# A change to a kernel

A Trainium2 kernel in raw Bass. Each change is traced through the code before it is run; then its result is given, and at the end why.

## The inputs

From the reference program:

~~~python
D_MODEL = 1024
BATCH = 1
SEQ = 256
DEPTH = 2
HEAD_DIM = 64
EPS = 1e-6
N_BRANCH = 3
CONV_WIDTH = D_MODEL
CONV_KERNEL = 31
RET_HEADS = 4
RET_QK_DIM = D_MODEL // RET_HEADS
RET_V_DIM = 2 * RET_QK_DIM
RET_CHUNK = 128
RET_THETA = 10000.0
ATTN_HEADS = D_MODEL // HEAD_DIM
ATTN_KV_HEADS = 4
ATTN_WINDOW = 128
ATTN_BLOCK = 128
ROPE_THETA = 500000.0
ROPE_DIM = HEAD_DIM // 4
IN_SPLITS = (
    2 * CONV_WIDTH,
    CONV_WIDTH,
    RET_HEADS * RET_QK_DIM,
    RET_HEADS * RET_QK_DIM,
    RET_HEADS * RET_V_DIM,
    RET_HEADS * RET_V_DIM,
    ATTN_HEADS * HEAD_DIM,
    ATTN_KV_HEADS * HEAD_DIM,
    ATTN_KV_HEADS * HEAD_DIM,
    ATTN_HEADS * HEAD_DIM,
    N_BRANCH * D_MODEL,
)
IN_WIDTH = sum(IN_SPLITS)
D_MIX = D_MODEL
N_Q_HEADS = 8
N_KV_HEADS = 2
GQA_GROUP = N_Q_HEADS // N_KV_HEADS
D_ATTN = N_Q_HEADS * HEAD_DIM
D_KV = N_KV_HEADS * HEAD_DIM
WINDOW = 128
ATT_BLOCK = 128
N_BUCKETS = 32
MAX_DISTANCE = 128
D_CONV = D_MIX // 4
CONV_WIDTH_2 = 3
def setup_inputs(seed=0):
    out = dict(first_inputs(seed))
    for name, value in second_inputs(seed + 1).items():
        if name != "x":
            out[name + "_2"] = value
    return out
def setup_inputs(seed=0):
    import zlib
    import numpy as np
    out = dict(_drawn_inputs(seed))
    spreads = {}
    factors = {'conv_b': 4.766,
     'conv_ln_g': 7.603,
     'conv_ln_b': 8.0,
     'q_norm_g': 8.0,
     'k_norm_g': 8.0,
     'attn_sink': 8.0,
     'norm1_g_2': 6.029,
     'norm2_g_2': 8.0,
     'q_norm_g_2': 8.0,
     'k_norm_g_2': 8.0,
     'attn_sink_2': 22.073,
     'sgu_b_2': 8.0,
     'out_norm_g_2': 6.944}
    for name, (base, spread) in spreads.items():
        noise = np.random.default_rng([zlib.crc32(name.encode()), seed]).standard_normal(out[name].shape)
        drawn = base * np.exp(spread * noise) if base else spread * noise
        out[name] = __import__('jax').numpy.asarray(drawn.astype(out[name].dtype))
    for name, factor in factors.items():
        out[name] = (out[name] * factor).astype(out[name].dtype)
    return out
~~~

## The kernel

This version passes the check below. Parts that the changes do not touch are left out, as marked.

~~~python
import numpy as np
from contextlib import ExitStack
import concourse.bass as bass
from concourse import mybir
F32 = mybir.dt.float32
F32R = mybir.dt.float32r
U32 = mybir.dt.uint32
ACT = mybir.ActivationFunctionType
ALU = mybir.AluOpType
AX = mybir.AxisListType
P = 128
DEPTH = 2
# ... lines 13 to 123 left out
class Steps:
# ... lines 125 to 130 left out
    def wait(self, n=None):
        self.engine.wait_ge(self.sem, self.n if n is None else n)
# ... lines 133 to 135 left out
def arena(nc, base):
    at = [base]
    def place(name, shape, dtype=F32, offset=None):
# ... lines 139 to 141 left out
        if offset is None:
# ... lines 143 to 165 left out
def first_layer(nc, env, l, inp):
# ... lines 167 to 217 left out
    with ExitStack() as cx:
# ... lines 219 to 225 left out
        S = {n: cx.enter_context(nc.semaphore("f_" + n)) for n in names}
# ... lines 227 to 249 left out
        with nc.Block() as block:
# ... lines 251 to 271 left out
            def _(pe):
# ... lines 273 to 292 left out
                for s in steps:
# ... lines 294 to 307 left out
                    elif kind == "A":
# ... lines 309 to 317 left out
                        for v in range(s["nu"]):
# ... lines 319 to 322 left out
                            for t in range(NT):
                                for k in range(4):
                                    kt = (4 * v + k) % KT
                                    ts_ = slice(t * P, (t + 1) * P)
# ... lines 327 to 359 left out
                    elif name == "attn_start":
                        def scores(p):
                            if p:
                                pe.wait_ge(S["s_masked"], p)
                            for hh in range(2):
                                r = slice(64 * hh, 64 * hh + 64)
# ... lines 366 to 435 left out
            def _(act):
                converted = [0]
                def heads(upto):
                    while converted[0] <= min(upto, U1 - 1):
# ... lines 440 to 443 left out
                        nc.scalar.activation(w_hi[:, u % NW, :], raw[:, u % NRAW, :], ACT.Copy).then_inc(S["hi_ready"], 1)
                        converted[0] += 1
                def half_tanh(n):
# ... lines 447 to 449 left out
                    nc.scalar.activation(tmp[:, q % 4, :], psA[:, n % 4, :], ACT.Tanh, scale=0.5).then_inc(S["tanh_ready"], 1)
                def cast_heads(first, dst, banks):
                    for b in range(banks):
                        act.wait_ge(S["small_ready"], first + b + 1)
                        nc.scalar.activation(dst[:, 2 * b:2 * b + 2, :], psS[:, (first + b) % 4, :].rearrange("p (a n) -> p a n", a=2),
                                             ACT.Copy, scale=0.5).then_inc(S["act_hi"], 1)
# ... lines 456 to 461 left out
                for kt in range(KT):
                    act.wait_ge(S["small_ready"], small["norm"] + kt // 2 + 1)
                    nc.scalar.activation(h_hi[:, kt, :], psS[:, (small["norm"] + kt // 2) % 4, (kt % 2) * T:(kt % 2 + 1) * T],
                                         ACT.Copy, scale=par["norm_g"][:, kt:kt + 1]).then_inc(S["h_hi_ready"], 1)
                asq = 0
                for s in steps:
# ... lines 468 to 487 left out
                    elif name in ("g0", "g1", "g2"):
                        for t in range(NT):
                            act.wait_ge(S["acc_read"], n + t + 1)
                            g = tg[:, t, j * CH:(j + 1) * CH]
                            nc.scalar.activation(g, g, ACT.Tanh, scale=0.5).then_inc(S["g_t"], 1)
# ... lines 493 to 497 left out
                    elif name == "conv_scale":
# ... lines 499 to 501 left out
                        nc.scalar.activation(tmpx8, cy[:, :, :], ACT.Tanh, scale=0.5).then_inc(S["conv_t"], 1)
                        act.wait_ge(S["conv_p"], 1)
                        nc.scalar.activation(a_hi[:, :, :], cy[:, :, :], ACT.Copy, scale=0.25).then_inc(S["act_hi"], 1)
                    elif name in ("tq", "tk"):
                        m = small[f"tq{j}" if name == "tq" else "tk"]
                        dst = qT if name == "tq" else kT
                        for b in range(2):
# ... lines 509 to 511 left out
                            nc.scalar.activation(dst[:, k:k + 2, :].rearrange("p a n -> p (a n)"), psS[:, (m + b) % 4, :], ACT.Copy).then_inc(S["small_read"], 1)
                    elif name == "rv":
                        act.wait_ge(S["unit_done"], s["u"] + s["nu"])
                        act.wait_ge(S["act_lo"], 1)
                        for t in range(NT):
                            act.wait_ge(S["acc_read"], n + t)
                            nc.scalar.activation(rv[:, t, j * CH:(j + 1) * CH], psA[:, (n + t) % 4, :], ACT.Copy).then_inc(S["acc_read"], 1)
                    elif name == "attn_start":
                        def exps(p):
                            act.wait_ge(S["s_negmax"], p + 1)
                            for i in range(4):
                                row = sm[:, p % 2, i * T:(i + 1) * T]
                                c = 4 * p + i
                                ins = nc.scalar.activation(row, row, ACT.Exp, bias=NMX[:, c:c + 1], accum_out=SUM[:, c:c + 1])
# ... lines 526 to 532 left out
                    elif name == "attn_probs":
# ... lines 534 to 536 left out
                        for hh in range(2):
                            nc.scalar.activation(pt[:, hh, :], psS[:, 2 + hh, :], ACT.Copy).then_inc(S["pt_read"], 1)
# ... lines 539 to 555 left out
            def _(pool):
                own = Steps(pool, S["pool_step"])
                def rstd(dst, src, width, scale, done):
                    own.link(nc.gpsimd.tensor_scalar(dst, src, scale, EPS, ALU.mult, ALU.add))
# ... lines 560 to 568 left out
                def modulation(u):
# ... lines 570 to 575 left out
                    by_c = env["c_act"][:, :].rearrange("p (k n) -> p k n", n=1).to_broadcast([P, KT, 256])
# ... lines 577 to 595 left out
            def _(dve):
# ... lines 597 to 654 left out
                bc8 = lambda ap: ap.rearrange("p (o n) -> p o n", o=1).to_broadcast([P, KT, T])
                def rotate_heads(x, t, heads_):
                    cos = con["cosa"][:, 8 * t:8 * t + 8].rearrange("p (a b n) -> p a b n", a=1, b=1).to_broadcast([P, heads_, 2, 8])
                    sin = con["sina"][:, 8 * t:8 * t + 8].rearrange("p (a b n) -> p a b n", a=1, b=1).to_broadcast([P, heads_, 2, 8])
# ... lines 659 to 667 left out
                for s in steps:
# ... lines 669 to 689 left out
                    elif name in ("aq", "akv"):
# ... lines 691 to 696 left out
                        for t in range(NT):
                            i = asq - NT + t
                            gain = (par["qg"] if nh == 8 else par["kg"]).rearrange("p (h n) -> p h n", h=1).to_broadcast([P, nh, 64])
# ... lines 700 to 706 left out
                            r = ARS[:, 8 * i:8 * i + nh].rearrange("p (h n) -> p h n", n=1).to_broadcast([P, nh, 64])
# ... lines 708 to 716 left out
                    elif name in ("rq", "rk"):
                        dst = rqT if name == "rq" else rkT
                        cos = con["cosr"].rearrange("p (a n) -> p a n", a=1).to_broadcast([P, 2, T])
                        sin = con["sinr"].rearrange("p (a n) -> p a n", a=1).to_broadcast([P, 2, T])
# ... lines 721 to 774 left out
                    elif name == "attn_start":
                        def masked(p):
# ... lines 777 to 779 left out
                            mask = con["mask"].rearrange("p (a n) -> p a n", a=1).to_broadcast([P, 2, CH])
# ... lines 781 to 785 left out
                            ns = NSINK[:, 2 * p:2 * p + 2].rearrange("p (h t) -> p h t", t=1).to_broadcast([P, 2, NT])
# ... lines 787 to 791 left out
                    elif name == "attn_values":
                        c = slice(4 * j, 4 * j + 4)
# ... lines 794 to 868 left out
NE = 128
# ... lines 870 to 896 left out
def prepare(nc, env, inp):
# ... lines 898 to 904 left out
    with ExitStack() as cx:
        psb = cx.enter_context(nc.psum_tensor("p_psb", [P, H2, CH], F32))
        names = "in_c in_rel x_copied c_tanh_ready c_sum c_ready neg_row bias_mm bias_rows bias_out".split()
        S = {n: cx.enter_context(nc.semaphore("p_" + n)) for n in names}
        with nc.Block() as block:
# ... lines 910 to 916 left out
            def _(act):
                act.dma_start(c_in[:, :], inp["c"]).then_inc(S["in_c"], 16)
                act.wait_ge(S["in_c"], 16)
                nc.scalar.activation(c_tanh[:, :], c_in[:, :], ACT.Tanh, scale=0.5).then_inc(S["c_tanh_ready"], 1)
# ... lines 921 to 927 left out
            def _(pe):
                pe.wait_ge(S["in_rel"], 32)
                pe.wait_ge(S["neg_row"], 1)
                for h in range(H2):
                    last = nc.tensor.matmul(psb[:, h, 0:BIAS_N], rel[0:33, h:h + 1].to_broadcast([33, P]), pick[0:33, :], start=True, stop=True)
# ... lines 933 to 944 left out
def second_mixer(nc, env, l, inp):
# ... lines 946 to 994 left out
    with ExitStack() as cx:
# ... lines 996 to 1002 left out
        S = {n: cx.enter_context(nc.semaphore("s_" + n)) for n in names}
# ... lines 1004 to 1012 left out
        with nc.Block() as block:
# ... lines 1014 to 1041 left out
            def _(pe):
# ... lines 1043 to 1063 left out
                for s in steps:
# ... lines 1065 to 1098 left out
                    elif name == "mix":
# ... lines 1100 to 1118 left out
                        def scores(p):
                            if p:
                                pe.wait_ge(S["s_masked"], 2 * p)
                            for hh in range(2):
                                r = slice(64 * hh, 64 * hh + 64)
# ... lines 1124 to 1127 left out
                        for p in range(4):
# ... lines 1129 to 1140 left out
                            v = slice((p // 2) * 64, (p // 2) * 64 + 64)
# ... lines 1142 to 1149 left out
                        for c in range(KT):
                            last = nc.tensor.matmul(psS[:, c // 4, (c % 4) * P:(c % 4 + 1) * P], G1[:, c:c + 1].to_broadcast([P, P]), ident[:, :],
# ... lines 1152 to 1164 left out
            def _(act):
                converted = [0]
                def heads(upto):
                    while converted[0] <= min(upto, U2 - 1):
# ... lines 1169 to 1172 left out
                        nc.scalar.activation(w_hi[:, u % NW, :], raw[:, u % NRAW, :], ACT.Copy).then_inc(S["hi_ready"], 1)
                        converted[0] += 1
                def h_heads(first, gain, shift):
                    for kt in range(KT):
                        act.wait_ge(S["small_ready"], first + kt // 2 + 1)
                        nc.scalar.activation(h_hi[:, kt, :], psS[:, (first + kt // 2) % 4, (kt % 2) * T:(kt % 2 + 1) * T], ACT.Identity,
                                             scale=gain[:, kt:kt + 1], bias=shift[:, kt:kt + 1]).then_inc(S["h_hi_ready"], 1)
# ... lines 1180 to 1187 left out
                for s in steps:
# ... lines 1189 to 1197 left out
                    elif name == "mix":
# ... lines 1199 to 1204 left out
                        def exps(p):
                            act.wait_ge(S["s_negmax"], p + 1)
                            for t in range(NT):
                                for hh in range(2):
                                    row = sm[:, p % 2, hh * 384:hh * 384 + P] if t == 0 else sm[:, p % 2, hh * 384 + P:hh * 384 + 384]
                                    c = 4 * p + 2 * t + hh
                                    ins = nc.scalar.activation(row, row, ACT.Exp, bias=NMX[:, c:c + 1], accum_out=SUM[:, c:c + 1])
                            ins.then_inc(S["s_exp"], 1)
                            for hh in range(2):
                                c = slice(4 * p + hh, 4 * p + hh + 3, 2)
# ... lines 1215 to 1217 left out
                        for p in range(4):
# ... lines 1219 to 1223 left out
                            for hh in range(2):
                                nc.scalar.activation(pt[:, hh, :], psS[:, 2 + hh, 0:384], ACT.Copy).then_inc(S["pt_read"], 1)
                        act.wait_ge(S["c_n"], 1)
                        for k in range(2):
                            nc.scalar.activation(a_hi[:, 4 + k, :], cy[:, k, :], ACT.Copy, scale=par["gain"][:, 4 + k:5 + k]).then_inc(S["a_hi_ready"], 1)
# ... lines 1229 to 1234 left out
                        for i in range(3):
                            act.wait_ge(S["small_ready"], small["tm"] + i + 1)
                            for kk in range(2):
                                kt = (0, 2, 6)[i] + kk
                                nc.scalar.activation(a_hi[:, kt, :], psS[:, (small["tm"] + i) % 4, kk * T:(kk + 1) * T], ACT.Copy,
                                                     scale=par["gain"][:, kt:kt + 1]).then_inc(S["a_hi_ready"], 1)
# ... lines 1241 to 1247 left out
            def _(pool):
                own = Steps(pool, S["pool_step"])
                def rstd(dst, src, width, scale, done):
                    own.link(nc.gpsimd.tensor_scalar(dst, src, scale, EPS, ALU.mult, ALU.add))
# ... lines 1252 to 1272 left out
            def _(dve):
# ... lines 1274 to 1313 left out
                V.tensor_tensor(sgw[:, :, :], sgw[:, :, :], caus[:, :].rearrange("p (a n) -> p a n", a=1).to_broadcast([P, 4, P]),
# ... lines 1315 to 1317 left out
                for s in steps:
# ... lines 1319 to 1323 left out
                    if name in ("q", "kvsu"):
# ... lines 1325 to 1331 left out
                        for t in range(NT):
                            i = i0 + t
                            gain = (par["qg"] if nh == 8 else par["kg"]).rearrange("p (h n) -> p h n", h=1).to_broadcast([P, nh, 64])
# ... lines 1335 to 1342 left out
                            r = ARS[:, at[i]:at[i] + nh].rearrange("p (h n) -> p h n", n=1).to_broadcast([P, nh, 64])
# ... lines 1344 to 1351 left out
                    elif name == "sv":
# ... lines 1353 to 1355 left out
                        V.tensor_tensor(sv[:, :, :].rearrange("p t (g n) -> p (t g) n", n=64), x,
                                        GSS.rearrange("p (g n) -> p g n", n=1).to_broadcast([P, 8, 64]), ALU.subtract).then_inc(S["acc_read"], 1)
# ... lines 1358 to 1377 left out
                    elif name == "mix":
# ... lines 1379 to 1389 left out
                        V.tensor_tensor(x, x, GRS.rearrange("p (g n) -> p g n", n=1).to_broadcast([P, 8, 64]), ALU.mult).then_inc(S["g_vn"], 1)
                        dve.wait_ge(S["c_sd"], 1)
                        own.link(V.reciprocal(rt[:, :], rt[:, :]))
                        V.tensor_tensor(cy[:, :, :], cy[:, :, :], rt[:, :].rearrange("p (a n) -> p a n", a=1).to_broadcast([P, 2, T]), ALU.mult).then_inc(S["c_n"], 1)
                        dve.wait_ge(S["g_mm"], 1)
                        mixed = psA[:, n_gate % 4, :].rearrange("p (t n) -> p t n", t=NT)
                        for g in range(4):
                            c = slice(g * 64, (g + 1) * 64)
                            ins = V.scalar_tensor_tensor(ys[:, :, c], mixed[:, :, c], par["sgu_b"][:, g:g + 1], su[:, :, c], ALU.add, ALU.mult)
                            ins.then_inc(S["acc_read"], 1) if g == 3 else own.step(ins)
                        def masked(p):
# ... lines 1401 to 1411 left out
                            ns = NSINK[:, 2 * p:2 * p + 2].rearrange("p (t h) -> p t h", t=1).to_broadcast([P, NT, 2])
                            V.tensor_tensor(nm2, nm2, ns, ALU.min).then_inc(S["s_negmax"], 1)
                        masked(0)
                        for p in range(4):
                            if p < 3:
                                masked(p + 1)
                            c = slice(4 * p, 4 * p + 4)
# ... lines 1419 to 1423 left out
                            r = RDEN[:, c].rearrange("p (t h n) -> p t h n", t=NT, n=1).to_broadcast([P, NT, 2, 64])
# ... lines 1425 to 1445 left out
                    elif name == "out":
                        for t in range(NT):
                            c = slice(j * CH, (j + 1) * CH)
# ... lines 1449 to 1457 left out
PQ = 16
ND = PQ + NE
NU = ND + NE
FIRST = 56
STAGED = 11
GROUP = 4
GROUPS = T // GROUP
HOTS = 3
RING = 3
BY_POOL = PQ + FIRST + STAGED + RING
def staged_after(g):
    n = (g + 1) * STAGED // GROUPS
    return PQ + FIRST + n - 1 if n > g * STAGED // GROUPS else None
def peer(nc, env, l, inp):
    x_dram = env["xd"]
    pb = arena(nc, env["base"])
    h_hi, h_lo, mod = env["h_hi"], env["h_lo"], env["mod"]
    i1T, i2T, gT = (pb("e_" + n, [P, T]) for n in ("i1T", "i2T", "gT"))
    ident = pb("e_ident", [P, P])
    iota = pb("e_iota", [P, P])
    raw = pb("e_raw", [P, RING, D])
    hi = pb("e_hi", [P, RING, D], F32R)
    lo = pb("e_lo", [P, RING, D], F32R)
    B = pb("e_b", [P, STAGED, T])
    hot_at = pb.at[0]
    hot1 = pb("e_hot1", [P, HOTS, GROUP, NE])
    hot2 = pb("e_hot2", [P, HOTS, GROUP, NE])
    A_at = pb.at[0]
    A = pb("e_a", [P, NE, T])
    assert pb.at[0] <= nc.sbuf_usable_end, (pb.at[0], nc.sbuf_usable_end)
    gact = pb("e_gact", [P, 2, T], offset=hot_at)
    g_hi = pb("e_ghi", [P, 2, T], F32R, offset=hot_at + 2048)
    g_lo = pb("e_glo", [P, 2, T], F32R, offset=hot_at + 4096)
    Xr = pb("e_x", [P, NT, D], offset=A_at)
    prod = pb("e_prod", [P, NT, D], offset=A_at + 8192)
    gate = pb("e_gate", [P, D], offset=A_at + 16384)
    late = arena(nc, A_at + FIRST * T * 4)
    keys = late("e_keys", [P, 16, NE])
    qp = late("e_qp", [P, 2, 2, T])
    sc = late("e_sc", [P, 8, 4, NE])
    sc2 = late("e_sc2", [P, 4, NE])
    tv = late("e_tv", [P, 2, NT, 8, 16])
    ti = late("e_ti", [P, 2, NT, 8, 16], U32)
    tf = late("e_tf", [P, 2, NT, 8, 16])
    cand = late("e_cand", [P, NT, 256])
    cand2 = late("e_cand2", [P, NT, 256])
    bv = late("e_bv", [P, NT, 8, 16])
    bp = late("e_bp", [P, NT, 8, 16], U32)
    bx = late("e_bx", [P, 2, NT, 8, 16], U32)
    bf = late("e_bf", [P, 2, NT, 8, 16])
    hots = late("e_hots", [P, 4, 16, 16])
    iv = late("e_iv", [P, 3, NT, P])
    esum = late("e_esum", [P, 16])
    assert late.at[0] <= A_at + NE * T * 4
    with ExitStack() as cx:
        ps = cx.enter_context(nc.psum_tensor("e_ps", [P, 8, CH], F32))
        names = """in_const in_keys raw0 raw1 raw2 in_x out_x hi_ready lo_pool lo_dve unit_done psd_read score_mm sc_copied
            dve_step t_sub t_exp iv_ready picks_mm picks_copied hot1_ready hot2_ready gated w_mm w_read_dve w_read_act
            staged_mult weighted g_hi_ready g_lo_ready gate_mm gate_ready prod_done x_done""".split()
        S = {n: cx.enter_context(nc.semaphore("e_" + n)) for n in names}
        raw_in = [S["raw0"], S["raw1"], S["raw2"]]
        psD = lambda n: ps[:, n % 4, 0:T]
        psS = lambda i: ps[:, 4 + i % 2, :]
        psW = lambda g: ps[:, 4 + g % 4, :].rearrange("p (k n) -> p n k", k=GROUP)
        psY = lambda t, c: ps[:, 4 + 2 * t + c, :]
        def lo_wait(engine, i):
            if i < BY_POOL:
                engine.wait_ge(S["lo_pool"], i + 1)
            else:
                engine.wait_ge(S["lo_dve"], i + 1 - BY_POOL)
        with nc.Block() as block:
            @block.sync
            def _(sp):
                n1 = COFF["iota"][0]
                def load(i):
                    if i < ND:
                        src = inp["down"][bass.ds(l * ND + i, 1), :, :]
                    else:
                        src = inp["up"][bass.ds(l * NE + (i - ND), 1), :, :]
                    if i >= RING:
                        lo_wait(sp, i - RING)
                    sp.dma_start(raw[:, i % RING, :], src.rearrange("o p n -> p (o n)")).then_inc(raw_in[i % RING], 16)
                for i in range(RING):
                    load(i)
                sp.dma_start(keys[:, :, :].rearrange("p g t -> p (g t)"), inp["keys"][bass.ds(l, 1), :, :].rearrange("o p n -> p (o n)")).then_inc(S["in_keys"], 16)
                sp.dma_start(ident[:, :], inp["consts"][:, 0:P]).then_inc(S["in_const"], 16)
                sp.dma_start(iota[:, :], inp["consts"][:, n1:n1 + P]).then_inc(S["in_const"], 16)
                for i in range(RING, NU):
                    load(i)
                    if i == ND + 64:
                        sp.wait_ge(S["g_lo_ready"], 32)
                        sp.dma_start(Xr[:, :, :], x_dram).then_inc(S["in_x"], 16)
                sp.wait_ge(S["x_done"], 4)
                sp.dma_start(x_dram, Xr[:, :, :]).then_inc(S["out_x"], 16)
                sp.wait_ge(S["out_x"], 16)
            @block.gpsimd
            def _(pool):
                for i in range(BY_POOL):
# ... lines 1556 to 1561 stand in the diff
                    lo_wait(pe, n)
                    if n >= 4:
                        pe.wait_ge(S["psd_read"], n - 3)
                    r = n % RING
                    for kt in range(KT):
                        c = slice(kt * P, (kt + 1) * P)
                        for i, (w, h) in enumerate(fp32_pieces(hi[:, r, c], lo[:, r, c], h_hi[:, kt, :], h_lo[:, kt, :])):
                            last = nc.tensor.matmul(psD(n), w, h, start=kt == 0 and i == 0, stop=kt == KT - 1 and i == 2)
                    last.then_inc(S["unit_done"], 1)
                def scores(h):
                    pe.wait_ge(S["psd_read"], 2 * h + 2)
                    if h >= 2:
                        pe.wait_ge(S["sc_copied"], h - 1)
                    for t in range(NT):
                        for k in range(2):
                            last = nc.tensor.matmul(psS(h)[:, (2 * t + k) * NE:(2 * t + k + 1) * NE], qp[:, h % 2, k, t * P:(t + 1) * P],
                                                    keys[:, 2 * h + k, :], start=True, stop=True)
                    last.then_inc(S["score_mm"], 1)
                def gates(g):
                    pe.wait_ge(S["gated"], g + 1)
                    pe.wait_ge(S["hot2_ready"], g + 1)
                    if g >= 4:
                        pe.wait_ge(S["w_read_act"], g - 3)
                    for k in range(GROUP):
                        last = nc.tensor.matmul(ps[:, 4 + g % 4, k * NE:(k + 1) * NE], hot2[:, g % HOTS, k, :], hot1[:, g % HOTS, k, :],
                                                start=True, stop=True)
                    last.then_inc(S["w_mm"], 1)
                def up(x):
                    lo_wait(pe, ND + x)
                    pe.wait_ge(S["g_lo_ready"], x + 1)
                    b, r = x % 2, (ND + x) % RING
                    for t in range(NT):
                        tok = slice(t * P, (t + 1) * P)
                        for i, g, w in ((0, g_hi, hi), (1, g_hi, lo), (2, g_lo, hi)):
                            for c in range(2):
                                last = nc.tensor.matmul(psY(t, c), g[:, b, tok], w[:, r, c * CH:(c + 1) * CH],
                                                        start=x == 0 and i == 0, stop=x == NE - 1 and i == 2)
                    last.then_inc(S["unit_done"], 1)
                down(0)
                down(1)
                pe.wait_ge(S["in_keys"], 16)
                for h in range(1, 8):
                    down(2 * h)
                    down(2 * h + 1)
                    scores(h - 1)
                down(PQ)
                scores(7)
                for n in range(PQ + 1, PQ + FIRST):
                    down(n)
                pe.wait_ge(S["in_const"], 32)
                pe.wait_ge(S["sc_copied"], 8)
                pe.wait_ge(S["iv_ready"], 1)
                for i in range(3):
                    for t in range(NT):
                        last = nc.tensor.transpose(ps[:, 4 + i, t * P:(t + 1) * P], iv[:, i, t, :], ident[:, :])
                    last.then_inc(S["picks_mm"], 1)
                for g in range(GROUPS):
                    gates(g)
                    n = staged_after(g)
                    if n is not None:
                        down(n)
                for n in range(PQ + FIRST + STAGED, ND):
                    down(n)
                pe.wait_ge(S["psd_read"], ND)
                for c in range(KT):
                    last = nc.tensor.matmul(ps[:, c // 4, (c % 4) * P:(c % 4 + 1) * P], mod[:, 40 + c:41 + c].to_broadcast([P, P]), ident[:, :],
                                            start=True, stop=True)
                last.then_inc(S["gate_mm"], 1)
                pe.wait_ge(S["w_read_act"], GROUPS)
                for x in range(NE):
                    up(x)
            @block.scalar
            def _(act):
                def head(i):
                    act.wait_ge(raw_in[i % RING], 16 * (i // RING + 1))
                    if i >= RING:
                        act.wait_ge(S["unit_done"], i - RING + 1)
                    nc.scalar.activation(hi[:, i % RING, :], raw[:, i % RING, :], ACT.Copy).then_inc(S["hi_ready"], 1)
                def take(n):
                    act.wait_ge(S["unit_done"], n + 1)
                    x = n - PQ
                    if x < 0:
                        h, k = divmod(n, 2)
                        if h >= 2 and k == 0:
                            act.wait_ge(S["score_mm"], h - 1)
                        ins = nc.scalar.activation(qp[:, h % 2, k, :], psD(n), ACT.Copy)
                    elif x < FIRST:
                        ins = nc.scalar.activation(A[:, x, :], psD(n), ACT.Gelu)
                    elif x < FIRST + STAGED:
                        ins = nc.scalar.activation(B[:, x - FIRST, :], psD(n), ACT.Gelu)
                    else:
                        w = x - FIRST - STAGED
                        if w >= 2:
                            act.wait_ge(S["weighted"], w - 1)
                        ins = nc.scalar.activation(gact[:, w % 2, :], psD(n), ACT.Gelu)
                    ins.then_inc(S["psd_read"], 1)
# ... lines 1658 to 1669 stand in the diff
                def weighted_head(x):
                    if x >= 2:
                        act.wait_ge(S["unit_done"], ND + x - 1)
                    if x < FIRST:
                        act.wait_ge(S["w_read_dve"], GROUPS)
                    elif x < FIRST + STAGED:
                        act.wait_ge(S["staged_mult"], 1)
                    else:
                        act.wait_ge(S["weighted"], x - FIRST - STAGED + 1)
                    nc.scalar.activation(g_hi[:, x % 2, :], A[:, x, :], ACT.Copy).then_inc(S["g_hi_ready"], 1)
                for i in range(RING):
                    head(i)
                for n in range(PQ + FIRST):
                    if n == PQ + FIRST - 4:
                        act.wait_ge(S["t_sub"], 1)
                        nc.scalar.activation(iv[:, 2, :, :], iv[:, 2, :, :], ACT.Exp).then_inc(S["t_exp"], 1)
                    take(n)
# ... lines 1687 to 1696 stand in the diff
                        take(n)
                        head(n + RING)
                n = staged_after(GROUPS - 1)
                take(n)
                head(n + RING)
                for n in range(PQ + FIRST + STAGED, ND):
                    take(n)
                    head(n + RING)
                    if n == ND - 2:
                        weighted_head(0)
                weighted_head(1)
                for x in range(NE):
                    if x + 2 < NE:
                        weighted_head(x + 2)
                    if x + RING < NE:
                        head(ND + x + RING)
                    if x == 40:
                        act.wait_ge(S["gate_mm"], 1)
                        act.wait_ge(S["g_lo_ready"], 32)
                        nc.scalar.activation(gate[:, :].rearrange("p (a n) -> p a n", a=2), ps[:, 0:2, :], ACT.Copy).then_inc(S["gate_ready"], 1)
            @block.vector
            def _(dve):
                own = Steps(dve, S["dve_step"])
                V = nc.vector
                kt4 = lambda x: x.rearrange("p k t s -> p (k t) s")
                def choose(h):
                    dve.wait_ge(S["sc_copied"], h + 1)
                    rows = [(t, k) for t in range(NT) for k in range(2)]
                    for t, k in rows:
                        own.step(V.max(tv[:, k, t, h, 0:8], sc[:, h, 2 * t + k, :]))
                    own.wait()
                    for t, k in rows:
                        own.step(V.match_replace(sc2[:, 2 * t + k, :], tv[:, k, t, h, 0:8], sc[:, h, 2 * t + k, :], -3.0e38))
                    for t, k in rows:
                        own.step(V.max_index(ti[:, k, t, h, 0:8], tv[:, k, t, h, 0:8], sc[:, h, 2 * t + k, :]))
                    own.wait(own.n - 4)
                    for t, k in rows:
                        own.step(V.max(tv[:, k, t, h, 8:16], sc2[:, 2 * t + k, :]))
                    own.wait()
                    for t in range(NT):
                        first = tv[:, 0, t, h, :].rearrange("p (a c) -> p a c", c=1).to_broadcast([P, 16, 16])
                        second = tv[:, 1, t, h, :].rearrange("p (a c) -> p a c", a=1).to_broadcast([P, 16, 16])
                        own.step(V.tensor_tensor(cand[:, t, :].rearrange("p (a c) -> p a c", a=16), first, second, ALU.add))
                    for t, k in rows:
                        own.step(V.max_index(ti[:, k, t, h, 8:16], tv[:, k, t, h, 8:16], sc2[:, 2 * t + k, :]))
                    own.wait(own.n - 4)
                    for t in range(NT):
                        own.step(V.max(bv[:, t, h, 0:8], cand[:, t, :]))
                    own.wait()
                    for t in range(NT):
                        own.step(V.match_replace(cand2[:, t, :], bv[:, t, h, 0:8], cand[:, t, :], -3.0e38))
                    for t in range(NT):
                        own.step(V.max_index(bp[:, t, h, 0:8], bv[:, t, h, 0:8], cand[:, t, :]))
                    own.wait(own.n - 2)
                    for t in range(NT):
                        own.step(V.max(bv[:, t, h, 8:16], cand2[:, t, :]))
                    own.wait()
                    for t in range(NT):
                        own.step(V.max_index(bp[:, t, h, 8:16], bv[:, t, h, 8:16], cand2[:, t, :]))
                    own.wait()
                def key_numbers(h):
                    own.step(V.tensor_scalar(bx[:, 0, :, h, :], bp[:, :, h, :], 4, None, ALU.logical_shift_right))
                    own.step(V.tensor_scalar(bx[:, 1, :, h, :], bp[:, :, h, :], 15, None, ALU.bitwise_and))
                    own.step(V.tensor_copy(kt4(tf[:, :, :, h, :]), kt4(ti[:, :, :, h, :])))
                    own.wait(own.n - 1)
                    own.link(V.tensor_copy(kt4(bf[:, :, :, h, :]), kt4(bx[:, :, :, h, :])))
                    which = kt4(bf[:, :, :, h, :]).rearrange("p q (s c) -> p q s c", c=1).to_broadcast([P, 4, 16, 16])
                    places = iota[:, 0:16].rearrange("p (q s c) -> p q s c", q=1, s=1).to_broadcast([P, 4, 16, 16])
                    own.link(V.tensor_tensor(hots[:, :, :, :], which, places, ALU.is_equal))
                    num = kt4(tf[:, :, :, h, :]).rearrange("p q (s c) -> p q s c", s=1).to_broadcast([P, 4, 16, 16])
                    own.link(V.tensor_tensor(hots[:, :, :, :], hots[:, :, :, :], num, ALU.mult))
                    own.step(V.tensor_reduce(iv[:, 0:2, :, h * 16:(h + 1) * 16].rearrange("p k t s -> p (k t) s"), hots[:, :, :, :], AX.X, ALU.add))
                def one_hots(g):
                    if g >= HOTS:
                        dve.wait_ge(S["w_mm"], g - HOTS + 1)
                    tokens = slice(g * GROUP, (g + 1) * GROUP)
                    for hot, picks, ready in ((hot1, i1T, "hot1_ready"), (hot2, i2T, "hot2_ready")):
                        V.tensor_tensor(hot[:, g % HOTS, :, :], iota[:, :].rearrange("p (a n) -> p a n", a=1).to_broadcast([P, GROUP, NE]),
                                        picks[:, tokens].rearrange("p (a n) -> p a n", n=1).to_broadcast([P, GROUP, NE]),
                                        ALU.is_equal).then_inc(S[ready], 1)
                def into_a(g):
                    dve.wait_ge(S["w_mm"], g + 1)
                    a = A[:, 0:FIRST, g * GROUP:(g + 1) * GROUP]
                    V.tensor_tensor(a, psW(g)[:, 0:FIRST, :], a, ALU.mult).then_inc(S["w_read_dve"], 1)
                def rest(i):
                    if BY_POOL <= i < NU:
                        dve.wait_ge(S["hi_ready"], i + 1)
                        V.tensor_tensor(lo[:, i % RING, :], raw[:, i % RING, :], hi[:, i % RING, :].bitcast(F32), ALU.subtract).then_inc(S["lo_dve"], 1)
                def weigh(n):
                    x = n - PQ
                    dve.wait_ge(S["psd_read"], n + 1)
                    V.tensor_tensor(A[:, x, :], A[:, x, :], gact[:, (x - FIRST - STAGED) % 2, :], ALU.mult).then_inc(S["weighted"], 1)
# ... lines 1789 to 1798 left out
                V.tensor_tensor(e, best, best[:, :, 0:1].to_broadcast([P, 16, 16]), ALU.subtract).then_inc(S["t_sub"], 1)
# ... lines 1800 to 1802 left out
                V.tensor_tensor(e, e, esum[:, :].rearrange("p (a c) -> p a c", c=1).to_broadcast([P, 16, 16]), ALU.mult).then_inc(S["iv_ready"], 1)
                for i, dst in enumerate((i1T, i2T, gT)):
# ... lines 1805 to 1807 left out
                dve.wait_ge(S["psd_read"], PQ + FIRST)
                for g in range(GROUPS):
# ... lines 1810 to 1812 left out
                into_a(GROUPS - 2)
                into_a(GROUPS - 1)
                dve.wait_ge(S["w_read_act"], GROUPS)
                first = PQ + FIRST + STAGED
                dve.wait_ge(S["psd_read"], first)
                a = A[:, FIRST:FIRST + STAGED, :]
                V.tensor_tensor(a, a, B[:, :, :], ALU.mult).then_inc(S["staged_mult"], 1)
                for n in range(first, ND):
                    weigh(n)
                    rest(n + RING)
# ... lines 1823 to 1825 left out
                for x in range(NE):
                    if x + 2 < NE:
                        weighted_rest(x + 2)
                    rest(ND + x + RING)
# ... lines 1830 to 1832 left out
                for n in range(4):
                    t, c = divmod(n, 2)
                    cols = slice(c * CH, (c + 1) * CH)
                    V.tensor_tensor(prod[:, t, cols], psY(t, c), gate[:, cols], ALU.mult).then_inc(S["prod_done"], 1)
                for n in range(4):
                    t, c = divmod(n, 2)
                    cols = slice(c * CH, (c + 1) * CH)
# ... lines 1840 to 1853 left out
    cut = w[r0:r0 + tiles * P, c0:c0 + cols]
# ... lines 1855 to 1894 left out
def second_arrays(c_2, rel_bias_2, w_ada_2, b_ada_2, norm1_g_2, norm2_g_2, w_in_2, q_norm_g_2, k_norm_g_2, attn_sink_2,
# ... lines 1896 to 1921 left out
    return dict(c=np.ascontiguousarray(columns(c_2[0])),
                rel=rel_bias_2, pick=pick, ada=ada, par2=par, ws2=ws2,
                sgw=np.ascontiguousarray(sgu_w_2.transpose(0, 3, 1, 2).reshape(DEPTH, P, 4 * P)),
                keys=np.ascontiguousarray(peer_sub_keys_2.transpose(0, 4, 1, 2, 3).reshape(DEPTH, P, 16 * NE)),
                down=np.concatenate([peer_wq_2.reshape(DEPTH, KT, P, PQ, P).transpose(0, 3, 2, 1, 4).reshape(DEPTH, PQ, P, D),
                                     peer_down_2.reshape(DEPTH, NE, NE, KT, P).transpose(0, 1, 4, 3, 2).reshape(DEPTH, NE, P, D)],
                                    axis=1).reshape(DEPTH * ND, P, D),
                up=peer_up_2.reshape(DEPTH * NE, NE, D))
# ... lines 1930 to 1949 left out
~~~

## The check

Each version is built for the chip and then run in the instruction-level simulator with its race detector on. The run must end, and the outputs must be finite and agree with the reference within bounds. A version can fail by a data race, a semaphore race, a deadlock, NaN or inf, wrong values, a read of memory that it has not written, or a refusal by the build. The simulator fills memory that was never written with NaN and refuses most reads of bytes that still belong to an earlier tile. The race detector takes semaphore waits and drains, with what follows from them, as order. Queue order serves between TensorE's matmuls and transposes, except in the row-tile case below; on another engine it does not order a compute instruction's write after an earlier compute instruction's read, whatever the distance. It also counts as data races, when nothing orders them, two engines on one PSUM bank and 32-partition quadrant, reads included; two matmuls from different row tiles of one tiling mode into one bank and quadrant; and two Pool instructions in which different Q7 cores both read or both write the same 16 partitions, the cores being counted from each operand's start partition. A wait on an engine's compute instruction covers its earlier compute instructions. Most reads of SBUF or PSUM bytes last written under another tensor's name are refused, padding included.

## Change 1, to the kernel above

~~~diff
--- before.py
+++ after.py
@@ -1556,6 +1556,12 @@
                     pool.wait_ge(S["hi_ready"], i + 1)
                     nc.gpsimd.tensor_tensor(lo[:, i % RING, :], raw[:, i % RING, :], hi[:, i % RING, :].bitcast(F32),
                                             ALU.subtract).then_inc(S["lo_pool"], 1)
+                for g in range(GROUPS):
+                    pool.wait_ge(S["hot1_ready"], g + 1)
+                    tokens = slice(g * GROUP, (g + 1) * GROUP)
+                    nc.gpsimd.tensor_tensor(hot1[:, g % HOTS, :, :], hot1[:, g % HOTS, :, :],
+                                            gT[:, tokens].rearrange("p (a n) -> p a n", n=1).to_broadcast([P, GROUP, NE]),
+                                            ALU.mult).then_inc(S["gated"], 1)
             @block.tensor
             def _(pe):
                 def down(n):
@@ -1658,12 +1664,6 @@
                 def scores_out(h):
                     act.wait_ge(S["score_mm"], h + 1)
                     nc.scalar.activation(sc[:, h, :, :].rearrange("p a n -> p (a n)"), psS(h), ACT.Copy).then_inc(S["sc_copied"], 1)
-                def gated(g):
-                    act.wait_ge(S["hot1_ready"], g + 1)
-                    for k in range(GROUP):
-                        row = hot1[:, g % HOTS, k, :]
-                        ins = nc.scalar.activation(row, row, ACT.Copy, scale=gT[:, g * GROUP + k:g * GROUP + k + 1])
-                    ins.then_inc(S["gated"], 1)
                 def to_a(g):
                     act.wait_ge(S["w_read_dve"], g + 1)
                     nc.scalar.activation(A[:, FIRST:NE, g * GROUP:(g + 1) * GROUP], psW(g)[:, FIRST:NE, :], ACT.Copy).then_inc(S["w_read_act"], 1)
@@ -1687,10 +1687,7 @@
                     if 3 <= n <= PQ and (n % 2 or n == PQ):
                         scores_out(n // 2 - 1)
                     head(n + RING)
-                gated(0)
                 for g in range(GROUPS):
-                    if g + 1 < GROUPS:
-                        gated(g + 1)
                     to_a(g)
                     n = staged_after(g - 1) if g else None
                     if n is not None:
~~~

### Trace

1. The hunks, in order.
   - Hunk 1 (Pool block): after the `for i in range(BY_POOL)` loop, a loop over 64 groups is appended. It waits `hot1_ready`, multiplies `hot1[:, g % HOTS, :, :]` in place by `gT` broadcast over NE, and increments `gated`.
   - Hunk 2 (ScalarE block): `gated(g)` is deleted. It waited `hot1_ready`, ran four ACTIVATE copies scaled by `gT` columns, and incremented `gated`.
   - Hunk 3 (ScalarE block): the calls `gated(0)` and `gated(g + 1)` go. `to_a(g)`, `staged_after(g - 1)` and their `take` and `head` remain.

2. Constants and shapes. GROUP is 4. SEQ is 256, so T = 256 and GROUPS = 64. PQ = 16, FIRST = 56, STAGED = 11 and RING = 3, so BY_POOL = 86. ND = 16 + 128 = 144.

3. Is the new operation legal on Pool? The output and first input are `hot1` slot g % 3, shape [128, 4, 128] fp32 in SBUF. The second input is `gT[:, 4g:4g+4]` with a zero step over 128, also in SBUF. GpSimd cannot access PSUM, but no operand is there. The op is a plain two-input multiply, which this Pool queue already runs in its subtract form. The product `hot1 * gT` is what the removed scaled copies formed, with one group as one instruction. Legality and value close.

4. Are the reads of `hot1` and `gT` ordered? `one_hots(g)` increments `hot1_ready` by one, and Pool waits g + 1, which covers the slot's write. `gT` is filled by VectorE in the loop `for i, dst in enumerate((i1T, i2T, gT))`, ahead of the `dve.wait_ge(S["psd_read"], PQ + FIRST)` and the group loop. The body of that copy is left out. A wait on a later VectorE instruction covers earlier ones under the check, so the `hot1_ready` wait covers it. Reuse of the slot: `one_hots(g)` for g ≥ 3 waits `w_mm` ≥ g - 2. That matmul waited `gated`, so it stands after the Pool read and write of that slot. Neighbouring Pool groups use different slots and the same partitions start at 0, so each core keeps its own 16. This closes.

5. When does Pool reach the new loop? The queue is in order, and the new `for g` has the indentation of `for i in range(BY_POOL)`, so it comes after all 86 trips. Each trip contains `pool.wait_ge(S["hi_ready"], i + 1)`. The last, i = 85, needs `hi_ready` ≥ 86. So the question is whether ScalarE can produce 86 heads without any `gated` increment.

6. Counting `hi_ready`. Only `head(i)` increments it.
   - `for i in range(RING): head(i)` gives heads 0, 1, 2, count 3.
   - `for n in range(PQ + FIRST)` runs n = 0 to 71, each ending in `head(n + RING)`: heads 3 to 74, count 75.
   - Then comes the group loop.

   Pool trips i = 0 to 74 can therefore pass, the last needing 75. Trip i = 75 needs 76, which is `head(75)`, issued when n = 72.

7. When is `head(75)` issued? In the group loop the order is `to_a(g)`, then `n = staged_after(g - 1) if g else None`, and, if there is an n, `take(n)` and `head(n + RING)`.
   - `staged_after(0)`: 11 // 64 = 0, not above 0, so None.
   - `staged_after(4)`: 55 // 64 = 0, None.
   - `staged_after(5)`: 66 // 64 = 1 > 0, so 72 + 1 - 1 = 72.

   So `head(75)` stands after `to_a(0)` up to `to_a(6)` on ScalarE. A middle value: `staged_after(31)` is 352 // 64 = 5 against 341 // 64 = 5, None. The last, `staged_after(63)`, gives 11 > 10, n = 82, and `head(85)` comes after the whole loop. Pool's loop therefore ends only after every `to_a`.

8. What does `to_a(0)` need? It runs `act.wait_ge(S["w_read_dve"], 1)`. The printed increment is in `into_a(g)`, and `into_a(0)` first runs `dve.wait_ge(S["w_mm"], 1)`. `w_mm` is incremented by `gates(g)`, and `gates(0)` first runs `pe.wait_ge(S["gated"], 1)`. `gated` now comes only from Pool's new loop, since hunk 2 removes the ScalarE source.

9. Closing the cycle.
   - Pool, trip i = 75, waits `hi_ready` ≥ 76 with the count at 75.
   - ScalarE would raise it through `head(75)`, but waits in `to_a(0)` for `w_read_dve` ≥ 1.
   - VectorE would raise that in `into_a(0)`, but waits for `w_mm` ≥ 1.
   - TensorE would raise that in `gates(0)`, but waits for `gated` ≥ 1.
   - Pool would raise that only after trips 75 to 85.

   Could anything outside break it? VectorE's `rest(i)` touches only i ≥ 86 and increments `lo_dve`, not `hi_ready`. The sync engine's loads increment none of `hi_ready`, `w_read_dve`, `w_mm` and `gated`. VectorE's group loop has lines left out (1810 to 1812), but `into_a` itself carries the `w_mm` wait wherever it is called, so those lines cannot free it unless they bypass it, and nothing printed suggests another source.

10. Did the earlier version escape this? There, `gated(0)` and `gated(1)` were on ScalarE ahead of `to_a(0)` and needed only `hot1_ready`. Pool's remaining 11 trips then followed the staged heads as they were issued. The old placement did not depend on Pool's loop having ended, so the count agrees with a passing start.

11. Could something else fail earlier? Before the stall no new instruction has executed: Pool is still in its old loop, and ScalarE has only lost instructions. `gates(0)` has not run, so neither `hot1` nor `psW` meets a new access. The 75 heads and the first 72 down units are unchanged. No data race or bad read precedes the stall.

12. Weighing. The new multiply is legal and its slot order holds by `hot1_ready`, `gated` and `w_mm`. Its place in the in-order Pool queue puts it behind heads that ScalarE issues only after the multiply's own result has gone through TensorE and VectorE. The wait cycle holds on every schedule, at group 0 of the first peer layer. The forecast is a deadlock.

Verdict before the run: it deadlocks (chance of passing: 2 in 100).

### Result

The version deadlocked.

~~~text
DeadlockException: Deadlock detected!
simulate(): machine quiescent with 37 timeline(s) still parked — deadlock:
  core 0 I-11309: parked on SemWait { wait: SyncWait { sync_type: semaphore, id: 241, ant_name: Some("e_gated"), wait_mode: sem_ge_imm, wait_value: Some(1), wait_reg: None }, receive_overhead_ns: 12 }
  core 0 I-15819: parked on SemWait { wait: SyncWait { sync_type: semaphore, id: 243, ant_name: Some("e_w_read_dve"), wait_mode: sem_ge_imm, wait_value: Some(1), wait_reg: None }, receive_overhead_ns: 8 }
  core 0 I-17567: parked on SemWait { wait: SyncWait { sync_type: semaphore, id: 242, ant_name: Some("e_w_mm"), wait_mode: sem_ge_imm, wait_value: Some(1), wait_reg: None }, receive_overhead_ns: 7 }
[cut]
~~~

## Trying a fix

Step 9 found this cycle. The cut message shows TensorE parked on `e_gated` at 1, ScalarE on `e_w_read_dve` at 1 and VectorE on `e_w_mm` at 1. Pool must multiply each group before the subtraction whose head follows that group's `to_a`, so its two loops need interleaving.

~~~diff
--- before.py
+++ after.py
@@ -1553,8 +1553,10 @@
             @block.gpsimd
             def _(pool):
-                for i in range(BY_POOL):
+                def pool_rest(i):
                     pool.wait_ge(S["hi_ready"], i + 1)
                     nc.gpsimd.tensor_tensor(lo[:, i % RING, :], raw[:, i % RING, :], hi[:, i % RING, :].bitcast(F32),
                                             ALU.subtract).then_inc(S["lo_pool"], 1)
+                for i in range(PQ + FIRST + RING):
+                    pool_rest(i)
                 for g in range(GROUPS):
                     pool.wait_ge(S["hot1_ready"], g + 1)
@@ -1563,4 +1565,8 @@
                                             gT[:, tokens].rearrange("p (a n) -> p a n", n=1).to_broadcast([P, GROUP, NE]),
                                             ALU.mult).then_inc(S["gated"], 1)
+                    n = staged_after(g - 1) if g else None
+                    if n is not None:
+                        pool_rest(n + RING)
+                pool_rest(BY_POOL - 1)
             @block.tensor
             def _(pe):
~~~

Pool runs subtractions 0 to 74 first, 75 to 84 inside the group loop and 85 last, so `lo_pool` still reaches 86 in order. Subtraction 75 follows multiply 6, all that `to_a(6)` and `head(75)` need from Pool. The later overlay of `gact` on `hot1` stays ordered through `gated`, `w_mm` and `w_read_dve`. The left-out VectorE lines 1810 to 1812 are the main risk, since they set how early `one_hots` runs; that risk looks small. Chance of passing: 91 in 100.

The patched version passed the check.

The run confirms that interleaving ends the stall with the multiply still on Pool; the patched version was not run on a chip. The patch cures the fault. It adds an order that the original did not have: at ten groups the next multiply queues behind a subtraction that waits for ScalarE's head, where ScalarE's `gated(g + 1)` preceded `to_a(g)`. The forecast's risk over lines 1810 to 1812 was a guess at left-out lines; the pass shows no fault there. No other place needs mending.

## Why change 1 failed

The deciding rule is in the code: a cycle of waits across in-order queues can never clear. The Trainium skill's PSUM page gives a strict FIFO Pool queue and its hang page lists unsatisfiable semaphore waits as a cause of hangs, so a chip would hang too (not run). Before the change the 86-trip loop was harmless because ScalarE's `gated(0)` and `gated(1)` preceded `to_a(0)` and needed only `hot1_ready`.

The trace in hindsight. Steps 5 to 9 decided it, and they hold. Step 4 rested partly on the left-out body that fills `gT`, and step 9 left lines of VectorE's group loop unseen. The result confirms three of the links; it does not tell `into_a(0)` from `one_hots(3)`, and Pool's wait is not among the printed ones. The patched version keeps the same multiply and slots, which supports the closings of steps 3 and 4 under the checker.

To carry over. When work moves to the end of another engine's in-order queue, check every wait in front of it: does the increment that meets it depend, directly or through other engines, on the moved work's own result? If one does, the cycle has to be broken: for instance, the moved work can stand before that wait, as the interleaving does here, or on another queue that is free of such a wait.
